# A change to a kernel

A Trainium2 kernel in raw Bass. Each change is traced through the code before it is run; then its result is given, and at the end why.

## The inputs

From the reference program:

~~~python
D_MODEL = 2048
BATCH = 1
SEQ = 256
DEPTH = 2
CHUNK = 64
N_A = DEPTH // 2
N_B = DEPTH - N_A
POOL_WINDOWS = (2, 4, 8, 16)
N_POOL_GROUPS = len(POOL_WINDOWS)
POOL_GC = D_MODEL // N_POOL_GROUPS
HEAD_DIM = 64
N_HEADS = D_MODEL // HEAD_DIM
KV_HEADS = N_HEADS // 8
GROUP = N_HEADS // KV_HEADS
WINDOW = 128
WIN_CHUNKS = WINDOW // CHUNK
ROT_DIM = HEAD_DIM // 4
ROPE_THETA = 500000.0
D_FF = ((8 * D_MODEL // 3 + 255) // 256) * 256
EPS = 1e-5
NEG = -1e30
kernel_name = "yoco_pool_swa_sink_hybrid"
_drawn_inputs = setup_inputs
def setup_inputs(seed: int = 0) -> dict:
    key = jax.random.key(seed)
    ks = jax.random.split(key, 16)
    f32 = jnp.float32
    D, F = D_MODEL, D_FF
    nrm = lambda k, shape, fan: jax.random.normal(k, shape, f32) * (fan ** -0.5)
    gain = lambda k, shape: 1.0 + 0.02 * jax.random.normal(k, shape, f32)
    return {
        "x": jax.random.normal(ks[0], (BATCH, SEQ, D), f32),
        "pool_norm": gain(ks[1], (N_A, D)),
        "pool_w": nrm(ks[2], (N_A, N_POOL_GROUPS, POOL_GC, POOL_GC), POOL_GC),
        "pool_b": 0.02 * jax.random.normal(ks[3], (N_A, N_POOL_GROUPS, POOL_GC), f32),
        "pool_scale": 0.5 + 0.1 * jax.random.normal(ks[4], (N_A, D), f32),
        "kv_norm": gain(ks[5], (D,)),
        "w_kv": nrm(ks[6], (D, 2 * KV_HEADS * HEAD_DIM), D),
        "attn_norm": gain(ks[7], (N_B, D)),
        "w_q": nrm(ks[8], (N_B, D, N_HEADS * HEAD_DIM), D),
        "sinks": jax.random.normal(ks[9], (N_B, N_HEADS), f32),
        "w_o": nrm(ks[10], (N_B, N_HEADS * HEAD_DIM, D), N_HEADS * HEAD_DIM),
        "ffn_norm": gain(ks[11], (DEPTH, D)),
        "w_gate": nrm(ks[12], (DEPTH, D, F), D),
        "w_up": nrm(ks[13], (DEPTH, D, F), D),
        "w_down": nrm(ks[14], (DEPTH, F, D), F),
        "final_norm": gain(ks[15], (D,)),
    }
def setup_inputs(seed=0):
    import zlib
    import numpy as np
    out = dict(_drawn_inputs(seed))
    spreads = {}
    factors = {'pool_norm': 5.41,
     'pool_b': 4.382,
     'kv_norm': 8.0,
     'attn_norm': 8.0,
     'sinks': 8.0,
     'ffn_norm': 2.925,
     'final_norm': 2.751}
    for name, (base, spread) in spreads.items():
        noise = np.random.default_rng([zlib.crc32(name.encode()), seed]).standard_normal(out[name].shape)
        drawn = base * np.exp(spread * noise) if base else spread * noise
        out[name] = __import__('jax').numpy.asarray(drawn.astype(out[name].dtype))
    for name, factor in factors.items():
        out[name] = (out[name] * factor).astype(out[name].dtype)
    return out
~~~

## The kernel

This version passes the check below. Parts that the changes do not touch are left out, as marked.

~~~python
from contextlib import ExitStack
from dataclasses import dataclass
import numpy as np
import concourse.bass as bass
from concourse import mybir
F32 = mybir.dt.float32
F32R = mybir.dt.float32r
ALU = mybir.AluOpType
ACT = mybir.ActivationFunctionType
AX_X = mybir.AxisListType.X
P = 128
D = 2048
S = 256
F = 5632
C = 512
T = S // P
KD = D // P
KF = F // P
NBLK = D // C
NFB = F // C
WINDOWS = (2, 4, 8, 16)
CHUNK = 64
NCH = S // CHUNK
DH = 64
GROUPS = 4
HPG = 8
PAIRS = HPG // 2
ROT = DH // 4
THETA = 500000.0
EPS = 1e-5
SCALE = DH ** -0.5
BANDW = P + max(WINDOWS)
RING = 4
LOADS_D = [(4 * i, 2, 2) for i in range(KD // 4)]
LOADS_F = [(4 * i, 2, 2) for i in range(8)] + [(32 + 3 * i, 2, 1) for i in range(4)]
def units_of(loads):
    out = []
    for k0, a, b in loads:
        out += [(k0, a, 0), (k0 + a, b, a * C)]
    return out
UNITS_D = units_of(LOADS_D)
UNITS_F = units_of(LOADS_F)
UD, UF = len(UNITS_D), len(UNITS_F)
SUM_TURNS = NFB - 2
SUM_UNITS = 19
# ... lines 46 to 52 stand in the diff
    block: int
    k0: int
    nth: int
    ready: int
    first: int
@dataclass
class Unit:
    pair: int
    form: str
    n_set: int
# ... lines 63 to 68 stand in the diff
class DownPlan:
    def __init__(self, sets, order):
        self.units, self.loads = [], []
        before = [-16 + 2 * (slot + 4) + 2 for slot in range(RING)]
        count = [0] * RING
        where = []
        for pair, text in enumerate(order):
            own = [(KF - 4 * sets[pair]) // 2] * 2
            assert text.count("s") == len(FORMS) * sets[pair] and [text.count("0"), text.count("1")] == own
            sums, k0 = 0, [4 * sets[pair]] * 2
            for mark in text:
                if mark == "s":
                    where.append((pair, FORMS[sums % len(FORMS)], sums // len(FORMS), None, None))
                    sums += 1
                else:
                    where.append((pair, "own", None, int(mark), k0[int(mark)]))
                    k0[int(mark)] += 2
        self.last_sum = [max(n for n, w in enumerate(where) if w[0] == p and w[1] != "own") for p in range(2)]
        self.end = [max(n for n, w in enumerate(where) if w[0] == p) + 1 for p in range(2)]
        needs = {}
        for n, (pair, form, n_set, m, k) in enumerate(where):
            if form == "own":
                needs.setdefault((pair, "own", m, k // 4 * 4), []).append(n)
            else:
                for slot in range(2):
                    needs.setdefault((pair, "sum", slot, 4 * n_set), []).append(n)
        tails = [[key for key in sorted(needs, key=lambda key: needs[key][0])
                  if key[0] == p and key[1] == "own" and needs[key][0] > self.last_sum[p]] for p in range(2)]
        turn = 0
        slots, loads = {}, {}
        for key in sorted(needs, key=lambda key: (needs[key][0], key[2])):
            pair, kind, m, k = key
            if kind == "sum":
                slot, block = m, 2 * pair + m
            else:
                block = 2 * pair + m
                if key in tails[pair]:
                    slot = (tails[pair].index(key) - len(tails[pair])) % RING
                else:
                    slot = 2 + turn % 2
                    turn += 1
            count[slot] += 1
            loads[key] = Load(slot, block, k, count[slot], before[slot], needs[key][0])
            self.loads.append(loads[key])
# ... lines 113 to 118 stand in the diff
        for n, (pair, form, n_set, m, k) in enumerate(where):
            if form == "own":
                dst = [(pair, m, t) for t in range(T)]
            else:
                dst = [(pair, {"B21": (0, 0), "T4": (0, 1), "B22": (1, 0)}.get(form, form))]
                dst = [(pair, *d[1]) if isinstance(d[1], tuple) else d for d in dst]
            banks.append(dst)
            for d in dst:
                opened.setdefault(d, n)
                closed[d] = n
# ... lines 129 to 139 stand in the diff
class Lap:
    n: object
    layers: int
    downs: int = 0
    def __add__(self, k):
        return Lap(self.n + k, self.layers, self.downs)
    def units(self, i=0):
        more = (SUM_UNITS - 16) * SUM_TURNS * self.layers + (len(DOWN[0].units) - 4 * UF) * self.downs
        return 8 * self.n + (more + i)
    def loads(self, slot):
        more = (-1 if slot < 2 else 1) * SUM_TURNS * self.layers + (DOWN[0].count[slot] - 4 * UF // 8) * self.downs
        return self.n + more
LAP_POOL = Lap(0, 0)
LAP_GU = [Lap(1, 0), Lap(44, 1, 1)]
LAP_GU_END = [Lap(21, 1), Lap(64, 2, 1)]
LAP_DOWN = [Lap(23, 1), Lap(66, 2, 1)]
LAP_KV = Lap(35, 1, 1)
LAP_Q = Lap(36, 1, 1)
LAP_O = Lap(40, 1, 1)
SUM_ORDER = ["B11", ("gate", 2), ("gate", 3), "B21", ("gate", 4), "T1", ("gate", 5), ("gate", 6), ("gate", 7), "T2",
             ("up", 2), "T3", "T4", ("up", 3), "B22", ("up", 4), ("up", 5), ("up", 6), ("up", 7)]
AT = {u: n for n, u in enumerate(SUM_ORDER)}
LOADED = {("gate", 2): (2, 1), ("gate", 4): (3, 1), ("gate", 6): (2, 2),
          ("up", 2): (3, 2), ("up", 4): (2, 3), ("up", 6): (3, 3)}
P1, P5, P6, P7 = 4, 5, 6, 7
JOB_GU = [4, 39]
JOB_DOWN = [26, 61]
JOB_KV = 30
JOB_Q = 31
JOB_O = 35
FILL_POOL, HI_POOL = 0, 0
FILL_DOWN, HI_DOWN = 4, 4
# ... lines 172 to 182 left out
def trunk(nc, x, pool_w, pool_rows, pool_scale, w_kv, w_q, w_o, w_gate, w_up, w_down, final_norm,
# ... lines 184 to 193 left out
    with ExitStack() as ctx:
# ... lines 195 to 273 left out
        acc = ctx.enter_context(nc.psum_tensor("acc", [P, 8, C], F32))
# ... lines 275 to 278 left out
        raw_in = [sem(f"raw_in{i}") for i in range(RING)]
        hi_ready = sem("hi_ready")
        unit_ready = sem("unit_ready")
        unit_used = sem("unit_used")
        job_out = sem("job_out")
# ... lines 284 to 298 left out
        pair_step = sem("pair_step")
# ... lines 300 to 326 left out
        band_ready = sem("band_ready")
        band0_in = sem("band0_in")
        half_in = sem("half_in")
        ident_ready = sem("ident_ready")
        consts_ready = sem("consts_ready")
        mix_full = sem("mix_full")
        mix_hi = sem("mix_hi")
        mix_free = sem("mix_free")
        ysc_done = sem("ysc_done")
        rope_step = sem("rope_step")
        kv_ready = sem("kv_ready")
        q_ready = sem("q_ready")
        s_full = sem("s_full")
        s_half = sem("s_half")
        stat = sem("stat")
        sinkd_ready = sem("sinkd_ready")
        p_exp = sem("p_exp")
        den_step = sem("den_step")
        p_norm = sem("p_norm")
        tile0_done = sem("tile0_done")
        half0_done = sem("half0_done")
        last_step = sem("last_step")
        res_ready = sem("res_ready")
        res_ready1 = sem("res_ready1")
        res_ready2 = sem("res_ready2")
        out_done = sem("out_done")
        def turn_lap(l, j):
            return LAP_GU[l] if j == 0 else LAP_GU_END[l]
        def sum_units(l, j):
            return SUM_UNITS * j + ((LAP_GU[l] + 2).units() - SUM_UNITS)
        def sum_loads(l, j, slot, n):
            each = 1 if slot < 2 else 3
# ... lines 359 to 366 stand in the diff
        def pair_bank(pair, t):
            return acc[:, bass.ds(2 * pair + t, 1), :].rearrange("p a n -> p (a n)")
        block = ctx.enter_context(nc.Block())
        @block.sync
        def _(sp):
            for t in range(T):
                for half in range(2):
                    cols = slice(half * D // 2, (half + 1) * D // 2)
                    sp.dma_start(h[:, t, cols], x_v[:, t, cols]).then_inc(x_in[2 * t + half], 16)
                if t == 0:
                    sp.dma_start(band[:, 0:1, :], bands[:, 0:1, :]).then_inc(band0_in, 16)
            sp.dma_start(gains[:, :, :], gain_cols).then_inc(gains_in, 16)
            def load(lap, i, w, k0, tiles, col):
                ready = lap.units(2 * i - 2 * RING + 2)
                if not isinstance(ready, int) or ready > 0:
                    sp.wait_ge(unit_ready, ready)
                slot = i % RING
                sp.dma_start(raw[:, slot, 0:tiles * C].rearrange("p (k n) -> p k n", k=tiles),
                             w[:, k0:k0 + tiles, bass.ds(col, C)]).then_inc(raw_in[slot], 16)
            def load_gate_up(l, j):
                for m, w in enumerate((gate_v[l], up_v[l])):
                    for i, (k0, a, b) in enumerate(LOADS_D):
                        load(turn_lap(l, j), 4 * m + i, w, k0, a + b, j * C)
            def load_sum_turn(l, j):
                before = sum_units(l, j)
                for slot, w, i, ready in ((0, gate_v[l], 0, -SUM_UNITS + AT["T4"] + 1),
                                          (1, up_v[l], 0, -SUM_UNITS + AT["B22"] + 1),
                                          (2, gate_v[l], 1, -SUM_UNITS + AT["up", 5] + 1),
                                          (3, gate_v[l], 2, 0),
                                          (2, gate_v[l], 3, AT["gate", 3] + 1),
                                          (3, up_v[l], 1, AT["gate", 5] + 1),
                                          (2, up_v[l], 2, AT["gate", 7] + 1),
                                          (3, up_v[l], 3, AT["up", 3] + 1)):
                    sp.wait_ge(unit_ready, before + ready)
                    sp.dma_start(raw[:, slot, :].rearrange("p (k n) -> p k n", k=4),
                                 w[:, 4 * i:4 * i + 4, bass.ds(j * C, C)]).then_inc(raw_in[slot], 16)
            def load_down(l):
                for one in DOWN[l].loads:
                    sp.wait_ge(unit_ready, LAP_DOWN[l].units(one.ready))
                    sp.dma_start(raw[:, one.slot, :].rearrange("p (k n) -> p k n", k=4),
                                 down_v[l][:, one.k0:one.k0 + 4, one.block * C:(one.block + 1) * C]
                                 ).then_inc(raw_in[one.slot], 16)
            sp.dma_start(raw[:, 0, 0:2 * C].rearrange("p (k n) -> p k n", k=2),
                         pool_v[0][:, 0:2, :]).then_inc(raw_in[0], 16)
# ... lines 411 to 413 left out
            for g in range(1, NBLK):
                load(LAP_POOL, g, pool_v[g], 0, 4, 0)
# ... lines 416 to 425 left out
            for i, (k0, a, c) in enumerate(LOADS_D):
                load(LAP_KV, i, kv_v, k0, a + c, 0)
            with sp.Fori(0, GROUPS) as g:
                for i, (k0, a, c) in enumerate(LOADS_D):
                    load(LAP_Q + g, i, q_v, k0, a + c, g * C)
            for n in range(0, 16, 2):
                job, i = O_FIRST[n]
                load(LAP_O, n // 2, o_v, 2 * i, 4, job * C)
            with sp.Fori(2, NBLK) as b:
                for i, (k0, a, c) in enumerate(LOADS_D):
                    load(LAP_O + b, i, o_v, k0, a + c, b * C)
# ... lines 437 to 450 left out
        def _(ac):
            def round_hi(lap, i, tiles, off, gain=None, k0=0, shift=0):
                if i % 2 == 0:
                    ac.wait_ge(raw_in[(i // 2) % RING], 16 * (lap.loads((i // 2) % RING) + i // 8 + 1))
                used = lap.units(i - RING + 1 + shift)
                if not isinstance(used, int) or used > 0:
                    ac.wait_ge(unit_used, used)
                slot = raw[:, (i // 2) % RING, off:off + tiles * C]
                if gain is None:
                    nc.scalar.activation(w_hi[:, i % RING, 0:tiles * C], slot, ACT.Copy).then_inc(hi_ready, 1)
                    return
                for kk in range(tiles):
                    last = nc.scalar.activation(w_hi[:, i % RING, kk * C:(kk + 1) * C],
                                                slot[:, kk * C:(kk + 1) * C], ACT.Copy,
# ... lines 465 to 510 left out
            def squares(job, c, blk, src=hblk):
                ac.wait_ge(job_out, job + 1)
# ... lines 513 to 524 left out
            def gate_out(l, j):
                job = JOB_GU[l] + 2 * j
                ac.wait_ge(unit_used, turn_lap(l, j).units(UD))
# ... lines 528 to 533 left out
                last.then_inc(job_out, 1)
# ... lines 535 to 560 left out
            def sum_turn(l, j):
                before = sum_units(l, j)
                for n, unit in enumerate(SUM_ORDER):
                    done = {0: -2, 1: -1, 2: 0, 3: 0}.get(n, n - RING + 1)
                    ac.wait_ge(unit_used, before + done)
                    if unit in HALF:
                        slot, off = HALF[unit]
                        if unit == "B11":
                            ac.wait_ge(raw_in[0], 16 * sum_loads(l, j, 0, 1))
                        elif unit == "B22":
                            ac.wait_ge(raw_in[1], 16 * sum_loads(l, j, 1, 1))
                        elif unit != "B21":
                            ac.wait_ge(t_sum, 4 * j + (4 * SUM_TURNS * l - 4 + int(unit[1])))
                    else:
                        first_of = (unit[0], unit[1] // 2 * 2)
                        slot, nth = LOADED[first_of]
                        off = UNITS_D[unit[1]][2]
                        if unit == first_of:
                            ac.wait_ge(raw_in[slot], 16 * sum_loads(l, j, slot, nth))
                    nc.scalar.activation(w_hi[:, n % RING, :], raw[:, slot, off:off + 2 * C],
# ... lines 581 to 586 left out
                    if n == 10:
                        ac.wait_ge(job_out, 2 * j + JOB_GU[l])
# ... lines 589 to 592 left out
                last.then_inc(job_out, 1)
            def gate_up(l, j, first):
                lap = turn_lap(l, j)
                for i in range(2 * UD):
                    k0, tiles, off = UNITS_D[i % UD]
                    round_hi(lap, i, tiles, off, shift=1 if not first and i < SUM_UNITS % RING else 0)
                    if first and l == 0:
# ... lines 600 to 606 left out
                    if first and l == 1 and i == 5:
                        turn_hi(FILL_O + 1, xT_hi, 12, G_FFN1)
                        squares(JOB_O + 3, 3, BLK_O + 3)
                    if first and i == 7:
                        root(2 + 2 * l)
                    if not first and 4 <= i < 12:
                        quad_move(l, j - 1, i - 4)
                    if not first and i == 13:
                        act_hi(l, j - 1)
                    if i == 10:
                        gate_out(l, j)
                    if first and i == 14:
                        ac.wait_ge(s_step, 5 * (l + 1))
                        nc.scalar.activation(s_hi[:, :, :, :], s_f[:, :, :, :], ACT.Copy).then_inc(s_rounded, 1)
            def down(l):
                plan, before = DOWN[l], LAP_DOWN[l].units()
                for n, unit in enumerate(plan.units):
                    ac.wait_ge(unit_used, before + n - RING + 1)
                    if n == unit.load.first or unit.form == "B22":
                        ac.wait_ge(raw_in[unit.load.slot], 16 * (LAP_DOWN[l].loads(unit.load.slot) + unit.load.nth))
                    if unit.form[0] == "T":
                        ac.wait_ge(d_sum, 4 * (sets_before(l, unit.pair) + unit.n_set) + int(unit.form[1]))
                    nc.scalar.activation(w_hi[:, n % RING, :], raw[:, unit.load.slot, unit.off:unit.off + 2 * C],
                                         ACT.Copy).then_inc(hi_ready, 1)
                    if n == 8:
                        act_hi(l, NFB - 1)
                    if n in SET_AT and SET_AT.index(n) < max(DOWN_SETS[l]):
                        m = SET_AT.index(n)
                        c = max(DOWN_SETS[0]) * l + m
                        ac.wait_ge(d_step, 5 * (c + 1))
                        nc.scalar.activation(d_hi[l][m][:, :, :, :], d_f[l][m][:, :, :, :], ACT.Copy).then_inc(d_rounded, 1)
                    for p in range(2):
                        if n == plan.last_sum[p] + 3:
                            ac.wait_ge(unit_used, before + plan.last_sum[p] + 1)
                            if p == 0:
                                ac.wait_ge(d_ready, max(DOWN_SETS[0]) * l + max(DOWN_SETS[l]))
                            elif l == 0:
                                ac.wait_ge(xt_full, 2)
                                ac.wait_ge(h_stored, BLK_DOWN[0] + 2)
                            else:
                                ac.wait_ge(pair_step, 8 * (2 * l + p))
                            nc.scalar.activation(hblk[:, 0, :], acc[:, P1, :], ACT.Copy).then_inc(d_copied, 1)
# ... lines 649 to 656 stand in the diff
            gate_up(0, 0, True)
            with ac.Fori(1, NFB - 1) as j:
                sum_turn(0, j)
            gate_up(0, NFB - 1, False)
            down(0)
            def exps(item):
                g, n = item // NCH, item % NCH
                keys = CHUNK if n == 0 else 2 * CHUNK
                e = n % 2
                ac.wait_ge(sinkd_ready, item + 1)
                if item >= 2:
                    before, half = (item - 2) // NCH, ((item - 2) % NCH) // 2
                    ac.wait_ge(t_full[e], FILL_G + FILL_Q * before + 1 + half + 1)
                nc.scalar.activation(esink[:, e, :], sinkd[:, e, :], ACT.Exp)
                for j in range(PAIRS):
                    last = nc.scalar.activation(prob[:, e, j, 0:keys],
                                                acc[:, WORK + e, j * P:j * P + keys], ACT.Exp,
                                                bias=nmax[:, e, j:j + 1], scale=SCALE,
                                                accum_out=rsum[:, e, j:j + 1])
                last.then_inc(p_exp, 1)
            def q_out(job, dst):
                pair = job % 2
                for t in range(T):
                    last = nc.scalar.activation(dst[:, t, :], acc[:, 2 * pair + t, :], ACT.Copy,
                                                scale=r[:, t:t + 1])
                last.then_inc(job_out, 1)
            def kv_out(job):
                pair = job % 2
                for t in range(T):
                    k_heads = acc[:, 2 * pair + t, 0:GROUPS * DH].rearrange("p (g d) -> p g d", g=GROUPS)
                    nc.scalar.activation(k_dup[:, t, :].rearrange("p (g a d) -> p g a d", g=GROUPS, a=2),
                                         k_heads.unsqueeze(2).to_broadcast([P, GROUPS, 2, DH]), ACT.Copy,
# ... lines 689 to 691 left out
                last.then_inc(job_out, 1)
# ... lines 693 to 725 left out
            for i, (k0, tiles, off) in enumerate(UNITS_D):
                round_hi(LAP_KV, i, tiles, off, G_KV, k0)
                if i == 5:
                    turn_hi(FILL_DOWN, xT_hi, 12)
                    squares(JOB_DOWN[0] + 3, 3, BLK_DOWN[0] + 3)
                if i == 7:
                    root(3)
            for g in range(GROUPS):
                for i, (k0, tiles, off) in enumerate(UNITS_D):
                    round_hi(LAP_Q + g, i, tiles, off, G_ATTN, k0)
                    if i == 2:
                        ac.wait_ge(unit_used, (LAP_Q + g).units())
# ... lines 738 to 756 left out
            for n, (job, i) in enumerate(O_FIRST):
                k0, tiles, off = UNITS_D[i]
                round_hi(LAP_O, n, tiles, (n % 2) * 2 * C)
                if n == 2:
                    ac.wait_ge(unit_used, LAP_O.units())
# ... lines 762 to 767 left out
            for b in range(2, NBLK):
                for i, (k0, tiles, off) in enumerate(UNITS_D):
                    round_hi(LAP_O + b, i, tiles, off)
# ... lines 771 to 794 left out
        def _(ve):
            def split_lo(lap, i, tiles, off, gain=None, k0=0):
                ve.wait_ge(hi_ready, lap.units(i + 1))
                slot = raw[:, (i // 2) % RING, off:off + tiles * C]
                if gain is None:
                    nc.vector.tensor_tensor(w_lo[:, i % RING, 0:tiles * C], slot,
# ... lines 801 to 803 left out
                for kk in range(tiles):
                    last = nc.vector.scalar_tensor_tensor(
                        out=w_lo[:, i % RING, kk * C:(kk + 1) * C], in0=slot[:, kk * C:(kk + 1) * C],
# ... lines 807 to 831 left out
            def pool_out(g):
# ... lines 833 to 843 left out
                last.then_inc(job_out, 1)
# ... lines 845 to 869 left out
            def residual_out(pair, c, used, blk, fill=None, turned=0):
# ... lines 871 to 875 left out
                last.then_inc(job_out, 1)
# ... lines 877 to 882 left out
            def up_out(l, j):
                job = JOB_GU[l] + 2 * j + 1
                pair = (JOB_GU[l] + 1) % 2
                ve.wait_ge(unit_used, turn_lap(l, j).units(2 * UD))
                ve.wait_ge(job_out, job)
# ... lines 888 to 891 left out
                last.then_inc(job_out, 1)
# ... lines 893 to 928 left out
            def act_turn(l, j, pb):
                ve.wait_ge(job_out, JOB_GU[l] + 2 * j + 2)
# ... lines 931 to 936 left out
            def quad_turn(l, j, t):
                ve.wait_ge(job_out, JOB_GU[l] + 2 * j + 2)
# ... lines 939 to 961 left out
            def sum_turn(l, j):
# ... lines 963 to 965 left out
                halves = {name: raw[:, slot, off:off + 2 * C] for name, (slot, off) in HALF.items()}
                for n, unit in enumerate(SUM_ORDER):
# ... lines 968 to 970 left out
                    else:
                        off = UNITS_D[unit[1]][2]
                        src = raw[:, LOADED[unit[0], unit[1] // 2 * 2][0], off:off + 2 * C]
                    nc.vector.tensor_tensor(w_lo[:, n % RING, :], src, w_hi[:, n % RING, :].bitcast(F32),
                                            ALU.subtract).then_inc(unit_ready, 1)
                    if n == 0:
                        ve.wait_ge(raw_in[1], 16 * sum_loads(l, j, 1, 1))
# ... lines 978 to 1030 left out
            def common_out(l, j):
                ve.wait_ge(common_step, 4 * (SUM_TURNS * l + j))
                ve.wait_ge(job_out, JOB_GU[l] + 2 * j + 1)
# ... lines 1034 to 1037 left out
                last.then_inc(job_out, 1)
            def gate_up(l, j, first):
                lap = turn_lap(l, j)
                for i in range(2 * UD):
                    k0, tiles, off = UNITS_D[i % UD]
                    split_lo(lap, i, tiles, off)
                    if first and l == 1 and i == 0:
                        turn_lo(HI_O, xT_lo, xT_hi, 8, G_FFN1)
                    if first and l == 0:
# ... lines 1047 to 1052 left out
                    if first and l == 1:
                        if i == 2:
                            residual_out((JOB_O + 3) % 2, 3, LAP_GU[1].units(), BLK_O + 3, FILL_O)
                        if i == 5:
                            turn_lo(HI_O + 1, xT_lo, xT_hi, 12, G_FFN1)
                    if first and i == 6:
                        sum_up(3 if l == 0 else BLK_O + 3)
                    if first and i == 8:
                        invert(2 + 2 * l)
                        ve.wait_ge(r_ready, 3 + 2 * l)
                    if first and i == 12:
                        act_sums(l)
                    if first and i == 15:
                        act_sums_lo(l)
                    if not first and i == 2:
                        common_up(l, j - 1)
                        common_out(l, j - 1)
                    if not first and i in (3, 4):
                        quad_turn(l, j - 1, i - 3)
                    if not first and i == 14:
                        act_lo(l, j - 1)
            def down_sums(l, m):
                c = max(DOWN_SETS[0]) * l + m
                xa = dsum.rearrange("p (h k) (t s) -> p h k t s", h=2, t=T)
                a11, a12, a21, a22 = (xa[:, h, :, t, :] for t in range(T) for h in range(2))
                f = d_f[l][m]
                if m == 0:
                    ve.wait_ge(at_full, NFB * (l + 1))
                    ve.wait_ge(unit_used, LAP_DOWN[l].units())
                else:
                    ve.wait_ge(d_step, 5 * c)
                nc.vector.tensor_tensor(dsum[:, :, :], hT_hi[:, 4 * m:4 * m + 4, :].bitcast(F32),
                                        hT_lo[:, 4 * m:4 * m + 4, :].bitcast(F32), ALU.add).then_inc(d_step, 1)
                ve.wait_ge(d_step, 5 * c + 1)
                nc.vector.tensor_tensor(f[:, 0, :, :], a21, a22, ALU.add).then_inc(d_step, 1)
                nc.vector.tensor_tensor(f[:, 2, :, :], a11, a21, ALU.subtract).then_inc(d_step, 1)
                ve.wait_ge(d_step, 5 * c + 2)
                nc.vector.tensor_tensor(f[:, 1, :, :], f[:, 0, :, :], a11, ALU.subtract).then_inc(d_step, 1)
                ve.wait_ge(d_step, 5 * c + 4)
                nc.vector.tensor_tensor(f[:, 3, :, :], a12, f[:, 1, :, :], ALU.subtract).then_inc(d_step, 1)
            def down_sums_lo(l, m):
                ve.wait_ge(d_rounded, max(DOWN_SETS[0]) * l + m + 1)
                nc.vector.tensor_tensor(d_lo[l][m][:, :, :, :], d_f[l][m][:, :, :, :], d_hi[l][m][:, :, :, :].bitcast(F32),
                                        ALU.subtract).then_inc(d_ready, 1)
            def pair_common(l, p, step):
# ... lines 1098 to 1103 stand in the diff
                    ve.wait_ge(d_copied, 2 * l + p + 1)
                    nc.vector.tensor_tensor(hblk[:, 0, :], acc[:, P6, :], hblk[:, 0, :], ALU.add).then_inc(pair_step, 1)
                if step == 1:
                    ve.wait_ge(pair_step, c + 2)
                    nc.vector.tensor_tensor(hblk[:, 1, :], acc[:, P7, :], hblk[:, 0, :], ALU.add).then_inc(pair_step, 1)
                    ve.wait_ge(pair_step, c + 3)
                    nc.vector.tensor_tensor(h[:, 1, first], hblk[:, 1, :], h[:, 1, first], ALU.add).then_inc(pair_step, 1)
                if step == 2:
                    ve.wait_ge(pair_step, c + 4)
                    nc.vector.tensor_tensor(hblk[:, :, :], acc[:, P5:P5 + 1, :].to_broadcast([P, T, C]), hblk[:, :, :],
                                            ALU.add).then_inc(banks_free, 1)
                if step == 3:
                    ve.wait_ge(banks_free, 2 * l + p + 1)
                    nc.vector.tensor_tensor(h[:, :, second], hblk[:, :, :], h[:, :, second],
                                            ALU.add).then_inc(pair_step, 4)
# ... lines 1119 to 1125 stand in the diff
                    return
                ve.wait_ge(unit_used, used)
                cols = slice(b * C, (b + 1) * C)
                for t in range(T):
                    last = nc.vector.tensor_tensor(h[:, t, cols], pair_bank(pair, t), h[:, t, cols], ALU.add)
                last.then_inc(job_out, 1)
            def down(l):
                plan, before = DOWN[l], LAP_DOWN[l].units()
                due = {}
                for n, unit in enumerate(plan.units):
                    ve.wait_ge(hi_ready, before + n + 1)
                    src = raw[:, unit.load.slot, unit.off:unit.off + 2 * C]
                    nc.vector.tensor_tensor(w_lo[:, n % RING, :], src, w_hi[:, n % RING, :].bitcast(F32),
                                            ALU.subtract).then_inc(unit_ready, 1)
                    halves = {name: raw[:, slot, off:off + 2 * C] for name, (slot, off) in HALF.items()}
# ... lines 1141 to 1148 stand in the diff
                        ve.wait_ge(d_sum, c + 1)
                        nc.vector.tensor_tensor(halves["T2"], halves["B22"], halves["T1"],
                                                ALU.subtract).then_inc(d_sum, 1)
                        due[n + 1], due[n + 2] = ("T3", c), ("T4", c)
                    if n in due:
                        form, c = due[n]
                        ve.wait_ge(d_sum, c + 2)
                        if form == "T3":
                            nc.vector.tensor_tensor(halves["T3"], halves["T2"], halves["B11"],
                                                    ALU.subtract).then_inc(d_sum, 1)
                        else:
                            nc.vector.tensor_tensor(halves["T4"], halves["B21"], halves["T2"],
                                                    ALU.subtract).then_inc(d_sum, 1)
                    if n == 2:
                        up_out(l, NFB - 1)
                    if 3 <= n < 7:
                        act_turn(l, NFB - 1, n - 3)
                    if n == 9:
                        act_lo(l, NFB - 1)
                    if n + 1 in SET_AT and SET_AT.index(n + 1) < max(DOWN_SETS[l]):
                        down_sums(l, SET_AT.index(n + 1))
                    if n - 1 in SET_AT and SET_AT.index(n - 1) < max(DOWN_SETS[l]):
                        down_sums_lo(l, SET_AT.index(n - 1))
                    for p in range(2):
                        if 0 <= n - plan.last_sum[p] - 4 < 4:
                            pair_common(l, p, n - plan.last_sum[p] - 4)
                    for b in range(NBLK - 1):
                        if n == out_after(l, b):
                            down_out(l, b)
                        if l == 0 and 1 <= n - out_after(l, b) < 5:
                            h_turn(0, b, [n - out_after(l, b) - 1])
                        if l == 0 and n == out_after(l, b) + 7:
# ... lines 1181 to 1251 left out
            for i, (k0, tiles, off) in enumerate(UNITS_D):
                split_lo(LAP_KV, i, tiles, off, G_KV, k0)
                if i == 2:
                    residual_out((JOB_DOWN[0] + 3) % 2, 3, LAP_KV.units(), BLK_DOWN[0] + 3, None, TURNED)
# ... lines 1256 to 1259 left out
            for g in range(GROUPS):
                for i, (k0, tiles, off) in enumerate(UNITS_D):
                    if g >= 2 and i == 2:
                        attention_step(g - 2, 7)
                    split_lo(LAP_Q + g, i, tiles, off, G_ATTN, k0)
# ... lines 1265 to 1279 left out
            for n, (job, i) in enumerate(O_FIRST):
                k0, tiles, off = UNITS_D[i]
# ... lines 1282 to 1290 left out
            for b in range(2, NBLK):
                for i, (k0, tiles, off) in enumerate(UNITS_D):
                    split_lo(LAP_O + b, i, tiles, off)
                    if b == 3 and i in (4, 7):
                        x_lo_part(1, i // 6, G_FFN1)
                    if b == 2 and i == 0:
                        residual_out(JOB_O % 2, 0, LAP_O.units(14), BLK_O, FILL_DOWN)
                        ve.wait_ge(job_out, JOB_O + 1)
                    if b == 2 and i == 4:
                        residual_out((JOB_O + 1) % 2, 1, LAP_O.units(16), BLK_O + 1, None, TURNED + 1)
                        ve.wait_ge(job_out, JOB_O + 2)
                    if i < 4:
                        h_turn(1, b - 2, [i])
                    if b == 3 and i == 5:
                        residual_out((JOB_O + 2) % 2, 2, (LAP_O + 3).units(), BLK_O + 2, None, TURNED + TURNED_O)
# ... lines 1306 to 1338 left out
            last_pair = (JOB_DOWN[1] + 3) % 2
            first_cols, second_cols = slice(0, C // 2), slice(C // 2, C)
            done = finish(0, [(slice(0, C), pair_bank(last_pair, 0), (tile0_done, 1))], 0)
            finish(1, [(first_cols, pair_bank(last_pair, 1), (half0_done, 1)),
                       (second_cols, acc[:, TURN, 0:C // 2], (unit_used, LAP_DOWN[1].units(len(DOWN[1].units))))], done)
        @block.tensor
        def _(te):
            def product(lap, i, at_hi, at_lo, k0, tiles, pair, first, last_unit, tokens=range(T), item=None):
                te.wait_ge(unit_ready, lap.units(i + 1))
                w = i % RING
                for kk in range(tiles):
                    k = k0 + kk
                    cols = slice(kk * C, (kk + 1) * C)
                    for t in tokens:
                        tok = slice(t * P, (t + 1) * P)
                        dst = pair_bank(pair, t)
                        end = last_unit and kk == tiles - 1
                        nc.tensor.matmul(dst, at_hi[:, k, tok], w_hi[:, w, cols], start=first and kk == 0, stop=False)
                        nc.tensor.matmul(dst, at_hi[:, k, tok], w_lo[:, w, cols], start=False, stop=False)
                        last = nc.tensor.matmul(dst, at_lo[:, k, tok], w_hi[:, w, cols], start=False, stop=end)
# ... lines 1359 to 1363 left out
            def pair_free(job):
                if not isinstance(job, int) or job >= 2:
                    te.wait_ge(job_out, job - 1)
# ... lines 1367 to 1375 left out
            def mix(g, tokens=range(T)):
                for t in tokens:
                    te.wait_ge(band_ready, t + 1 if g == 0 else t + 3)
                for b in range(2):
                    if MIX[g] == WORK and g > 0:
                        te.wait_ge(mix_free, 2 * MIX.index(WORK, 0 if g == 2 else 2) + b + 1)
# ... lines 1382 to 1417 left out
            te.wait_ge(job_out, 1)
# ... lines 1419 to 1421 left out
            te.wait_ge(job_out, 2)
# ... lines 1423 to 1425 left out
            te.wait_ge(job_out, 3)
            turn(hblk, FILL_POOL + 2)
            def sum_turn(l, j):
# ... lines 1429 to 1442 left out
                def of_sum(form):
                    return (lambda kk: s_hi[:, form, kk, :]), (lambda kk: s_lo[:, form, kk, :])
                for n, unit in enumerate(SUM_ORDER):
# ... lines 1446 to 1460 left out
                    else:
                        m, u = unit
                        if u == 2:
                            te.wait_ge(job_out, 2 * j + (JOB_GU[l] + (0 if m == "up" else -1)))
# ... lines 1465 to 1478 left out
            def gate_up(l, j, first):
                lap = turn_lap(l, j)
                for m in range(2):
                    job = JOB_GU[l] + 2 * j + m
                    pair_free(job)
                    for u, (k0, tiles, _) in enumerate(UNITS_D):
                        if first and m == 0 and u % 2 == 0:
# ... lines 1486 to 1492 left out
                        if first and m == 0 and u == 2:
                            te.wait_ge(job_out, JOB_GU[l])
                            turn(hblk, [FILL_POOL + 3, FILL_O + 1][l])
            def down(l):
                plan, before = DOWN[l], LAP_DOWN[l].units()
                te.wait_ge(at_lo, NFB * l + NFB - 1)
                asked = set()
                for n, unit in enumerate(plan.units):
                    if l == 1 and n >= len(plan.units) - RING:
                        break
                    p = unit.pair
                    if unit.form == "own":
                        touched = [2 * p + unit.block]
                    else:
                        touched = {"B21": [2 * p], "T4": [2 * p], "B22": [2 * p + 1]}.get(unit.form, [])
                    for b in touched:
                        if b not in asked:
                            pair_free(JOB_DOWN[l] + b)
                            asked.add(b)
                    if unit.form == "own":
# ... lines 1513 to 1517 left out
                    k1, k2 = 4 * unit.n_set, 4 * unit.n_set + 2
                    banks = {"B11": acc[:, P1, :], "B21": pair_bank((JOB_DOWN[l] + 2 * p) % 2, 0),
                             "T1": acc[:, P5, :], "T2": acc[:, P6, :], "T3": acc[:, P7, :],
                             "T4": pair_bank((JOB_DOWN[l] + 2 * p) % 2, 1),
                             "B22": pair_bank((JOB_DOWN[l] + 2 * p + 1) % 2, 0)}
                    if unit.form == "B11" and unit.n_set == 0:
# ... lines 1524 to 1527 left out
                    if p == 0 and unit.form == "T1" or unit.n_set >= DOWN_SETS[l][0]:
                        te.wait_ge(d_ready, max(DOWN_SETS[0]) * l + unit.n_set + 1)
                    te.wait_ge(unit_ready, before + n + 1)
                    for kk in range(2):
                        cols = slice(kk * C, (kk + 1) * C)
                        start, stop = unit.opens[0] and kk == 0, unit.closes[0] and kk == 1
                        if unit.form in ("B11", "B21", "T4"):
                            k = (k1 if unit.form == "B11" else k2) + kk
                            tok = second_tok if unit.form == "T4" else first_tok
                            x_hi, x_lo = hT_hi[:, k, tok], hT_lo[:, k, tok]
                        else:
                            form = {"T1": 0, "T2": 1, "T3": 2, "B22": 3}[unit.form]
                            x_hi, x_lo = d_hi[l][unit.n_set][:, form, kk, :], d_lo[l][unit.n_set][:, form, kk, :]
                        dst = banks[unit.form]
# ... lines 1542 to 1545 left out
            def down_product(l, n, unit, tokens):
                te.wait_ge(unit_ready, LAP_DOWN[l].units(n + 1))
                for kk in range(2):
                    k = unit.k0 + kk
                    cols = slice(kk * C, (kk + 1) * C)
                    for t in tokens:
                        tok = slice(t * P, (t + 1) * P)
                        dst = pair_bank((JOB_DOWN[l] + 2 * unit.pair + unit.block) % 2, t)
# ... lines 1554 to 1566 left out
            for u, (k0, tiles, _) in enumerate(UNITS_D):
# ... lines 1568 to 1572 left out
                if u == 2:
                    te.wait_ge(job_out, JOB_KV)
# ... lines 1575 to 1674 left out
            for b in range(2, NBLK):
                pair_free(JOB_O + b)
                for u, (k0, tiles, _) in enumerate(UNITS_D):
                    product(LAP_O + b, u, oT_hi, oT_lo, k0, tiles, (JOB_O + b) % 2, u == 0, u == UD - 1)
                    if b == 3 and u == 5:
                        te.wait_ge(job_out, JOB_O + 3)
# ... lines 1681 to 1686 left out
            units = DOWN[1].units
            ends = range(len(units) - RING, len(units))
            for n in ends:
                last = down_product(1, n, units[n], [0])
            last.then_inc(tile0_done, 1)
            tok = slice((T - 1) * P, T * P)
            for part in range(2):
                dst = (pair_bank((JOB_DOWN[1] + NBLK - 1) % 2, T - 1)[:, 0:C // 2], acc[:, TURN, 0:C // 2])[part]
                for n in ends:
                    for kk in range(2):
                        k = units[n].k0 + kk
                        cols = slice(kk * C + part * C // 2, kk * C + (part + 1) * C // 2)
                        begin = part == 1 and n == ends[0] and kk == 0
                        end = n == ends[-1] and kk == 1
                        nc.tensor.matmul(dst, hT_hi[:, k, tok], w_hi[:, n % RING, cols], start=begin, stop=False)
                        nc.tensor.matmul(dst, hT_hi[:, k, tok], w_lo[:, n % RING, cols], start=False, stop=False)
                        last = nc.tensor.matmul(dst, hT_lo[:, k, tok], w_hi[:, n % RING, cols], start=False, stop=end)
# ... lines 1704 to 1708 left out
        def _(gp):
# ... lines 1710 to 1723 left out
            def store(job, c):
                gp.wait_ge(job_out, job + 1)
# ... lines 1726 to 1729 left out
            with gp.Fori(0, NBLK) as b:
                store(JOB_DOWN[0] + b, b)
# ... lines 1732 to 1748 left out
            gp.wait_ge(job_out, JOB_KV + 1)
            rotate(k_dup, HPG, 0).then_inc(kv_ready, 1)
            for g in range(GROUPS):
                gp.wait_ge(job_out, JOB_Q + g + 1)
# ... lines 1753 to 1756 left out
            with gp.Fori(0, NBLK - 1) as b:
                gp.wait_ge(job_out, JOB_DOWN[1] + b + 1)
# ... lines 1759 to 1778 left out
    both = np.stack([np.concatenate([cos, cos], 1), np.concatenate([-sin, sin], 1)]).astype(np.float32)
# ... lines 1780 to 1805 left out
~~~

## The check

Each version is built for the chip and then run in the instruction-level simulator with its race detector on. The run must end, and the outputs must be finite and agree with the reference within bounds. A version can fail by a data race, a semaphore race, a deadlock, NaN or inf, wrong values, a read of memory that it has not written, or a refusal by the build. The simulator fills memory that was never written with NaN and refuses most reads of bytes that still belong to an earlier tile.

## Change 1, to the kernel above

~~~diff
--- before.py
+++ after.py
@@ -46,7 +46,7 @@
 FORMS = ("B11", "B21", "T1", "T2", "T3", "T4", "B22")
 HALF = {"B11": (0, 0), "B21": (0, 2 * C), "T1": (1, 0), "T2": (1, 0), "T3": (0, 0), "T4": (0, 2 * C), "B22": (1, 2 * C)}
 DOWN_SETS = [(2, 2), (3, 4)]
-DOWN_ORDER = [('00000000s0ss0s0ss0s000s0ss0s1ss1s01111111111111111', '00s0ss0s0ss0s000s0ss0s0ss0s00000111111111111111111'), ('00000000s0ss0s0ss0s00s1ss1s1ss1s1s1ss1s1ss1s001111111', '0s0ss0s0ssss0ss0s0ssss0ss0s0ssss0ss0s0sss011111111111111')]
+DOWN_ORDER = [('000000000000s0ss0s0ss0s001s1ss1s1ss1s1111111111111', '00s0ss0s0ss0s000s0ss0s0ss0s00000111111111111111111'), ('000000000000s0ss0s0ss0s11s1ss1s1ss1s11s1ss1s1ss1s1111', '00sss0ss0ss00sss0ss0ss00sss0ss0ss00sss1ss1ss111111111111')]
 @dataclass
 class Load:
     slot: int
@@ -63,6 +63,7 @@
     block: int
     k0: int
     load: Load
+    second: object
     off: int
     opens: tuple
     closes: tuple
@@ -113,6 +114,7 @@
             before[slot] = 1 + max(n for n in needs[key]
                                    if kind == "own" or m == 0 and where[n][1] in ("B11", "B21", "T3", "T4")
                                    or m == 1 and where[n][1] not in ("B11", "B21"))
+        self.loads.sort(key=lambda one: (one.ready, one.first, one.slot))
         self.count = count
         opened, closed = {}, {}
         banks = []
@@ -129,11 +131,11 @@
         self.block_end = [[max(closed[p, m, t] for t in range(T)) for m in range(2)] for p in range(2)]
         for n, (pair, form, n_set, m, k) in enumerate(where):
             if form == "own":
-                load, off = loads[pair, "own", m, k // 4 * 4], k % 4 * C
+                load, second, off = loads[pair, "own", m, k // 4 * 4], None, k % 4 * C
             else:
                 slot, off = HALF[form]
-                load = loads[pair, "sum", slot, 4 * n_set]
-            self.units.append(Unit(pair, form, n_set, m, k, load, off,
+                load, second = loads[pair, "sum", slot, 4 * n_set], loads[pair, "sum", 1, 4 * n_set]
+            self.units.append(Unit(pair, form, n_set, m, k, load, second, off,
                                    tuple(opened[d] == n for d in banks[n]), tuple(closed[d] == n for d in banks[n])))
 DOWN = [DownPlan(DOWN_SETS[l], DOWN_ORDER[l]) for l in range(2)]
 @dataclass
@@ -359,8 +361,12 @@
             return each * j + ((LAP_GU[l] + 2).loads(slot) - each + n)
         def out_after(l, b):
             plan = DOWN[l]
-            end = plan.block_end[b // 2][b % 2]
-            return max(end + 4, plan.last_sum[b // 2] + 8) if b % 2 == 0 else end + 3
+            end, pair_at = plan.block_end[b // 2][b % 2], plan.last_sum[b // 2] + 4
+            if l == 0:
+                return max(end + 4, pair_at + 4) if b % 2 == 0 else end + 3
+            return pair_at + 4 if pair_at <= end + 3 < pair_at + 4 else end + 3
+        def whole_after(l, b):
+            return max(out_after(l, b), DOWN[l].last_sum[b // 2] + 7)
         SET_AT = [10 + 3 * n for n in range(4)]
         def sets_before(l, pair):
             return sum(DOWN_SETS[0]) * l + (DOWN_SETS[l][0] if pair else 0)
@@ -649,8 +655,9 @@
                         if l == 1 and p == 1 and n == plan.last_sum[p] + 4:
                             nc.scalar.dma_start(gfin[:, :], final_norm.partition_broadcast(P)).then_inc(gfin_in, 16)
                     for b in range(NBLK - 1):
-                        if n == out_after(l, b) + 2:
+                        if n == whole_after(l, b) + 2:
                             cols = slice(b * C, (b + 1) * C)
+                            ac.wait_ge(pair_step, 8 * (2 * l + b // 2 + 1))
                             squares(JOB_DOWN[l] + b, b, BLK_DOWN[l] + b, hblk if l == 0 else h[:, :, cols])
                         if l == 0 and n == out_after(l, b) + 6:
                             x_hi_part(0, b)
@@ -1098,6 +1105,9 @@
                 first = slice(2 * p * C, (2 * p + 1) * C)
                 second = slice((2 * p + 1) * C, (2 * p + 2) * C)
                 c = 8 * (2 * l + p)
+                for m in range(2):
+                    if step == 3 * m and l == 1 and out_after(l, 2 * p + m) < DOWN[l].last_sum[p] + 4:
+                        ve.wait_ge(job_out, JOB_DOWN[l] + 2 * p + m + 1)
                 if step == 0:
                     ve.wait_ge(unit_used, LAP_DOWN[l].units(DOWN[l].last_sum[p] + 1))
                     nc.vector.tensor_tensor(h[:, 0, first], acc[:, P1, :], h[:, 0, first], ALU.add).then_inc(pair_step, 1)
@@ -1119,7 +1129,8 @@
             def down_out(l, b):
                 used = LAP_DOWN[l].units(DOWN[l].block_end[b // 2][b % 2] + 1)
                 pair = (JOB_DOWN[l] + b) % 2
-                ve.wait_ge(pair_step, 8 * (2 * l + b // 2 + 1))
+                if l == 0 or out_after(l, b) > DOWN[l].last_sum[b // 2] + 7:
+                    ve.wait_ge(pair_step, 8 * (2 * l + b // 2 + 1))
                 if l == 0:
                     residual_out(pair, b, used, BLK_DOWN[0] + b, None, b)
                     ve.wait_ge(job_out, JOB_DOWN[0] + b + 1)
@@ -1141,8 +1152,7 @@
                     if unit.form != "own":
                         c = 4 * (sets_before(l, unit.pair) + unit.n_set)
                     if unit.form == "B11":
-                        two = plan.loads[plan.loads.index(unit.load) + 1]
-                        ve.wait_ge(raw_in[1], 16 * (LAP_DOWN[l].loads(1) + two.nth))
+                        ve.wait_ge(raw_in[1], 16 * (LAP_DOWN[l].loads(1) + unit.second.nth))
                         nc.vector.tensor_tensor(halves["T1"], halves["T1"], halves["B11"],
                                                 ALU.subtract).then_inc(d_sum, 1)
                     if unit.form == "T1":
~~~

### Trace

1. Diff inventory, in order.
 - `DOWN_ORDER`: new unit orders, `DOWN_SETS` unchanged. Touches the w_hi/w_lo rings, raw slots and psum bank order.
 - `Unit.second`: new field holding the slot-1 load of the same set.
 - `self.loads.sort(...)`: changes DMA issue order on the sync queue.
 - Unit construction passes `second`.
 - `out_after` gets a new rule for l=1. `whole_after` is new.
 - ACT `down`: squares move to `whole_after + 2` and gain a `pair_step` wait.
 - `pair_common`: new `job_out` waits before steps 0 and 3.
 - `down_out`: the `pair_step` wait becomes conditional.
 - VE B11: uses `unit.second.nth`.

2. Do the asserts hold? Layer 0 pair 0 has s at 12,14,15,17,19,20,22 and 26,28,29,31,33,34,36, with 18 zeros and 18 ones, 50 units. Pair 1 is the old string. Layer 1 pair 0: three sets end at 22, 35, 48, with 16 zeros and 16 ones, 53 units. Layer 1 pair 1: four sets start at 2, 13, 24, 35 (last s at 43), with 14 and 14, 56 units. All match `(KF - 4*sets)/2`. Layer 0 keeps 100 units, so `Lap.units` and the ring phase do not move.

3. Are slots reused too early? Layer 0 pair 0 has its last sum at 36. Own loads (30,32) sit in slot 2 and (35,37) in slot 3. The tails at 38,40,42,44,46,48 take slots 2,3,0,1,2,3 with ready 33,38,35,37,40,42, each at or below its first unit. Layer 1 pair 0: tails 49 and 51 take slots 2 and 3, ready 43 and 48. Layer 1 pair 1 (local): tails from 44 take 2,3,0,1,2,3 with ready 35,42,43,44,46,48. Every load has `ready <= first`.

4. Can the sorted queue block itself? A load with ready r needs units below r. Their loads have ready at most their first unit, which is below r, so they sort earlier. Within a slot ready rises strictly, so `nth` order survives. Layer 0 pair 1 still ends on slots 0,1,2,3, which LAP_KV's first loads expect. After the sort the old `index + 1` could name another load, and `second` names the right one directly.

5. Does the tighter form `sss0ss0ss` break the in-place sums? Global B11=55, B21=56, T1=57, T2=59, T3=60, T4=62, B22=63. VE makes T1 at 55, T2 at 57, T3 at 58, T4 at 59. ACT needs them at 57, 59, 60, 62 behind `d_sum` c+1 to c+4. T4 overwrites B21 at VE 59, and B21's ACT read at 56 was covered by `hi_ready`. No producer waits on a later consumer.

6. Are the d sets ready? VE finishes `d_lo` at n = 11, 14, 17, 20. The first T1 is at 15 and the next at 28 or 29, so PE's `d_ready` waits can be met.

7. `out_after`, with numbers.
 - Layer 0: block 0 ends at T4=34, giving max(38,44)=44. Block 1 ends at 49, giving 52. Block 0's lo part is at 51, so the two do not overlap. The `pair_step` wait stays for l=0.
 - Layer 1 pair 0: last_sum 48, pair_at 52. Block 0 ends at 46, and 49 is below 52, so it is output at 49. Block 1 ends at 52, and 55 lies in 52..55, so it moves to 56.
 - Layer 1 pair 1: last_sum 96, pair_at 100. Block 2 ends at 95, so it is output at 98.
 Blocks 0 and 2 are now output before `pair_common` (52..55 and 100..103).

8. Is VE's own double update of h ordered? Block 0: `down_out` adds at 49 and raises `job_out` to 62. Step 0 at 52 waits for 61+0+1 = 62. Block 2: 98 raises it to 64, and step 0 at 100 waits for 64. Block 1 at 56 satisfies 56 > 55, so it waits `pair_step` 24. The increments per pair are 1+1+1+1+4 = 8, which fits.

9. PSUM banks: block 0 is job 61, pair 1, banks 2 and 3. VE reads them after 47 units while PE writes job 62 in banks 0 and 1. Job 63's first unit at 53 waits `job_out` 62. Job 64 starts with B22 at 63 and waits 63, given at VE n=56. P1 and P5 to P7 are freed by step 2 at n=54, before B11 at 55. PE's own wait on that is in left-out lines.

10. ACT squares: `whole_after` gives 55, 56, 103, so squares run at 57, 58, 105, below 109. They wait `pair_step` 24, 24, 32 as well as `job_out`. ACT therefore reads complete blocks. Moving this reader off `job_out` alone confirms that `job_out` no longer means the block is final.

11. Who else takes `job_out` of layer 1 as "block final"? GpSimd does: `with gp.Fori(0, NBLK - 1) as b:` then `gp.wait_ge(job_out, JOB_DOWN[1] + b + 1)`. That is 62, 63, 64, and the diff leaves it alone. In the old code each such count followed `ve.wait_ge(pair_step, ...)`, so it covered the common sums as well. The body is left out, but a per-block wait over blocks 0..2 of the last layer points to work on h for the final norm.

12. Follow block 2. `job_out` reaches 64 at VE n=98. Step 0 then writes `h[:, 0, first]` at n=100 and step 1 writes `h[:, 1, first]` at n=101, with `first` being block 2. If GpSimd reads h after `job_out` 64, nothing printed orders it against those writes. `gfin` is requested at ACT n=100. Waiting for it would order blocks 0 and 1, since ACT passed `pair_step` 24 at n=57, but not block 2: ACT has waited for `pair_step` 32 only at n=105. Engines run independently without a semaphore.

13. Could a hidden wait close this? A GpSimd wait on the squares' completion would, since squares now follow `pair_step`. An in-place GpSimd update of h would need such a wait already, but the explicit `job_out` wait would then be redundant. Its presence suggests an out-of-place read guarded by `job_out` only. The deciding lines are left out.

14. Weighing: the load plan, slot reuse, sums, banks and VE/ACT ordering all close. The open place is GpSimd's reading of block 2 (and perhaps block 0) on a `job_out` count that now comes before `pair_common`'s writes to the same columns. The forecast is a data race on h between VE and GpSimd, held with moderate confidence because a hidden wait could order it.

Verdict before the run: it fails with a data race (chance of passing: 46 in 100).

### Result

The version passed the check.

## Why change 1 passed

A near version failed with a data race:

~~~text
PsumBankConflict: PSUM bank conflict (core 0): PE WRITE(acc) and the earlier DVE READ(acc) both use PSUM bank 2, partitions 0-31, and nothing orders them: the earlier instruction is DVE instruction #1423 and engine PE is only synchronized with DVE instructions through #1421.
Prior Instruction I-5335 : DVE TensorTensor wait:S[unit_used]>=633 out=[dt.float32@h_49_set:[[4096, 128], [1, 512]]] in=[dt.float32@acc_set+1024:[[4096, 128], [1, 512]], dt.float32@h_49_set:[[4096, 128], [1, 512]]] op=AluOpType.add 
[cut]
~~~

From that version to this one:

~~~diff
--- before.py
+++ after.py
@@ -362,6 +362,10 @@
         def out_after(l, b):
             plan = DOWN[l]
-            end = plan.block_end[b // 2][b % 2]
-            return max(end + 4, plan.last_sum[b // 2] + 8) if b % 2 == 0 else end + 3
+            end, pair_at = plan.block_end[b // 2][b % 2], plan.last_sum[b // 2] + 4
+            if l == 0:
+                return max(end + 4, pair_at + 4) if b % 2 == 0 else end + 3
+            return pair_at + 4 if pair_at <= end + 3 < pair_at + 4 else end + 3
+        def whole_after(l, b):
+            return max(out_after(l, b), DOWN[l].last_sum[b // 2] + 7)
         SET_AT = [10 + 3 * n for n in range(4)]
         def sets_before(l, pair):
@@ -652,6 +656,7 @@
                             nc.scalar.dma_start(gfin[:, :], final_norm.partition_broadcast(P)).then_inc(gfin_in, 16)
                     for b in range(NBLK - 1):
-                        if n == out_after(l, b) + 2:
+                        if n == whole_after(l, b) + 2:
                             cols = slice(b * C, (b + 1) * C)
+                            ac.wait_ge(pair_step, 8 * (2 * l + b // 2 + 1))
                             squares(JOB_DOWN[l] + b, b, BLK_DOWN[l] + b, hblk if l == 0 else h[:, :, cols])
                         if l == 0 and n == out_after(l, b) + 6:
@@ -1101,4 +1106,7 @@
                 second = slice((2 * p + 1) * C, (2 * p + 2) * C)
                 c = 8 * (2 * l + p)
+                for m in range(2):
+                    if step == 3 * m and l == 1 and out_after(l, 2 * p + m) < DOWN[l].last_sum[p] + 4:
+                        ve.wait_ge(job_out, JOB_DOWN[l] + 2 * p + m + 1)
                 if step == 0:
                     ve.wait_ge(unit_used, LAP_DOWN[l].units(DOWN[l].last_sum[p] + 1))
@@ -1122,5 +1130,6 @@
                 used = LAP_DOWN[l].units(DOWN[l].block_end[b // 2][b % 2] + 1)
                 pair = (JOB_DOWN[l] + b) % 2
-                ve.wait_ge(pair_step, 8 * (2 * l + b // 2 + 1))
+                if l == 0 or out_after(l, b) > DOWN[l].last_sum[b // 2] + 7:
+                    ve.wait_ge(pair_step, 8 * (2 * l + b // 2 + 1))
                 if l == 0:
                     residual_out(pair, b, used, BLK_DOWN[0] + b, None, b)
~~~

The riskiest place is the meaning of `job_out`: a plain count, so block outputs must be issued in job order. With the new layer 1 order, pair 0 has `last_sum` 48, block 0 ends at 46 and block 1 at 52.

The near version's `out_after` gave block 0 max(50, 56) = 56 and block 1 55. Block 1 raised `job_out` to 62 first, and `pair_free` for job 63 took that as block 0 read. Job 63 shares banks 2 and 3 with job 61.

The message fits. `acc_set+1024` is bank 2, and `unit_used>=633` is 586 + 47, block 0's output. PE was synchronized only through #1421, likely block 1's last add, while #1423 still read bank 2.

Here `return pair_at + 4 if pair_at <= end + 3 < pair_at + 4 else end + 3` gives 49 and 56, then 98 for block 2. The conditional `pair_step` wait keeps VectorE from waiting at 49 for steps it issues at 52 to 55. The added `job_out` waits order the two updates of `h`.

In the passing kernel `last_sum` was 43 and the outputs fell at 51 and 55, so the old formula kept the order. The deciding rule, that a count names a job only if jobs finish in order, comes from the code. The PSUM page makes a bank collision a hardware error. This pass does not settle the chip.

The trace in hindsight. The forecast was wrong. Steps 11 to 14 built a race on `gp.wait_ge(job_out, JOB_DOWN[1] + b + 1)`, assuming that nothing else held GpSimd back from `h`. The run reports no such race, so the passing version does not have that second fault; what orders or avoids the access stands in unprinted lines.

Step 13 also drew a false inference: the presence of a `job_out` wait does not show that it is the only guard. The printed ACT path pairs a `pair_step` wait with the `job_out` wait inside `squares`.

Steps 7 and 9 had the decisive numbers right: outputs at 49, 56 and 98, and job 63 waiting for `job_out` 62. They never stated that these outputs must rise in block order. Putting the new order into the old line `return max(end + 4, plan.last_sum[b // 2] + 8) if b % 2 == 0 else end + 3` gives 56 before 55, which shows what the new branch is for. That weighs towards a repair already made. The other recounted numbers hold.

To carry over. When a schedule change moves the points where several jobs raise one shared counter, compute each point and check that they still rise in job order, because a bank-free wait reads the count as a job's name.
